# A change to a kernel

A Trainium2 kernel in raw Bass. Each change is traced through the code before it is run; then its result is given, and at the end why.

## The inputs

From the reference program:

~~~python
D_MODEL = 2048
BATCH = 1
SEQ = 1024
DEPTH = 1
DEC_BATCH = 1
DEC_SEQ = 64
PAST_LEN = 256
CHUNK = 64
E_POOL = 1024
N_POOL_GROUPS = 4
POOL_GROUP = E_POOL // N_POOL_GROUPS
POOL_WINDOWS = (2, 4, 8, 16)
POOL_BUF = max(POOL_WINDOWS) - 1
E_CONV = 1024
CONV_WIDTH = 3
CONV_BUF = CONV_WIDTH - 1
SPLIT_SIZES = (E_POOL, E_POOL, E_CONV, E_CONV, E_CONV, E_CONV, D_MODEL, D_MODEL)
IN_COLS = sum(SPLIT_SIZES)
SPLIT_IDX = tuple(int(i) for i in np.cumsum(SPLIT_SIZES)[:-1])
EPS = 1e-6
kernel_name = 'hybrid_pool_shortconv_gated_stream_step'
_drawn_inputs = setup_inputs
def setup_inputs(seed: int = 0) -> dict:
    key = jax.random.key(seed)
    ks = jax.random.split(key, 14)
    f32 = jnp.float32
    return {
        'x_prompt': jax.random.normal(ks[0], (BATCH, SEQ, D_MODEL), f32),
        'x_sample': jax.random.normal(ks[1], (DEC_BATCH, DEC_SEQ, D_MODEL), f32),
        'state_pool': jax.random.normal(ks[2], (DEPTH, DEC_BATCH, POOL_BUF, E_POOL), f32),
        'state_conv': jax.random.normal(ks[3], (DEPTH, DEC_BATCH, CONV_BUF, E_CONV), f32),
        'norm_g': 1.0 + 0.02 * jax.random.normal(ks[4], (DEPTH, D_MODEL), f32),
        'w_in': jax.random.normal(ks[5], (DEPTH, D_MODEL, IN_COLS), f32) * D_MODEL ** -0.5,
        'b_gate': 0.02 * jax.random.normal(ks[6], (DEPTH, 2 * D_MODEL), f32),
        'w_pool_mix': jax.random.normal(ks[7], (DEPTH, N_POOL_GROUPS, POOL_GROUP, POOL_GROUP), f32) * POOL_GROUP ** -0.5,
        'pool_scale': 1.0 + 0.02 * jax.random.normal(ks[8], (DEPTH, E_POOL), f32),
        'w_conv': jax.random.normal(ks[9], (DEPTH, CONV_WIDTH, E_CONV), f32) * CONV_WIDTH ** -0.5,
        'w_proj_pool': jax.random.normal(ks[10], (DEPTH, E_POOL, D_MODEL), f32) * E_POOL ** -0.5,
        'w_proj_conv': jax.random.normal(ks[11], (DEPTH, E_CONV, D_MODEL), f32) * E_CONV ** -0.5,
        'w_out': jax.random.normal(ks[12], (DEPTH, D_MODEL, D_MODEL), f32) * D_MODEL ** -0.5,
        'final_norm_g': 1.0 + 0.02 * jax.random.normal(ks[13], (D_MODEL,), f32),
    }
def setup_inputs(seed=0):
    import zlib
    import numpy as np
    out = dict(_drawn_inputs(seed))
    spreads = {}
    factors = {}
    for name, (base, spread) in spreads.items():
        noise = np.random.default_rng([zlib.crc32(name.encode()), seed]).standard_normal(out[name].shape)
        drawn = base * np.exp(spread * noise) if base else spread * noise
        out[name] = __import__('jax').numpy.asarray(drawn.astype(out[name].dtype))
    for name, factor in factors.items():
        out[name] = (out[name] * factor).astype(out[name].dtype)
    return out
~~~

## The kernel

This version passes the check below. Parts that the changes do not touch are left out, as marked.

~~~python
from contextlib import ExitStack
import concourse.bass as bass
from concourse import mybir
F32 = mybir.dt.float32
F32R = mybir.dt.float32r
ALU = mybir.AluOpType
ACT = mybir.ActivationFunctionType
P = 128
EPS = 1e-6
WINDOWS = (2, 4, 8, 16)
def bass_hybrid_stream_step(nc, x_prompt, x_sample, state_pool, state_conv, norm_g, w_in, b_gate,
                            w_pool_mix, pool_scale, w_conv, w_proj_pool, w_proj_conv, w_out,
                            final_norm_g, y_prompt, y_sample, new_pool_prompt, new_conv_prompt,
                            new_pool_sample, new_conv_sample):
    _, SEQ, D = x_prompt.shape
    DEC = x_sample.shape[1]
    E = w_proj_pool.shape[1]
    POOL_BUF = state_pool.shape[2]
    CONV_BUF = state_conv.shape[2]
    TAPS = w_conv.shape[1]
    GROUP = w_pool_mix.shape[2]
    HALO = POOL_BUF + CONV_BUF
    TOK = SEQ + DEC
    TH = TOK // 2
    HC = TH // 2
    A = 6 * P
    AH = A // 2
    B = TOK - A
    TT = -(-TOK // P)
    AT = A // P
    BT = -(-B // P)
    KD = D // P
    KE = E // P
    KQ = 4
    NG = E // GROUP
    R = 4
    assert KD == 4 * KQ and KE == 2 * KQ and NG == len(WINDOWS) and GROUP == 2 * P
    assert TH % 4 == 0 and TOK % P == DEC == BT * P - B
    NQ = 7
    TARGET = ((0, 0), (1, 1), (0, 1), (0, 1), (1, 1), (0, 0), (1, 0))
    XA, ZA, V, BG, CG, ZB, GA = (k * NG for k in range(7))
    GB = GA + 2 * NG
    ORDER, KIND = [], []
# ... lines 44 to 52 left out
    NOUT = D // (2 * P)
    H0, H1, YA, YB, M0, M1 = range(6)
    SIZES = (NIN, NIN, NOUT, NOUT, NOUT, NOUT)
    FIRST = [sum(SIZES[:ph]) for ph in range(7)]
    NP = FIRST[6]
    NS = NQ * NP
    CONV0 = 4 * NG
    GB0 = 8 * NG
    NB = D // P
    def phase(g):
        return max(ph for ph in range(6) if FIRST[ph] <= g)
    def is_partial(g):
        return phase(g) in (H1, M1)
# ... lines 66 to 76 left out
    def ring(g):
# ... lines 78 to 84 stand in the diff
    def is_kept(g):
        return g + 1 in (FIRST[H1], FIRST[M1])
    stored_after, n_stored = {}, [0, 0, 0]
    for g in range(FIRST[M1]):
        ph, j = phase(g), position(g)
# ... lines 90 to 94 left out
        stored_after[g] = n_stored[ring(g)]
    with ExitStack() as ctx:
        def sem(name):
            return ctx.enter_context(nc.semaphore(name))
        def tile(name, shape, dt=F32):
            return ctx.enter_context(nc.sbuf_tensor(name, [P, *shape], dt))
        OPS_B = NQ * KQ * 2 * TH * 4
        PB_B = 2 * TOK * 4
        XE_N = POOL_BUF + SEQ + POOL_BUF + DEC
        U_N = CONV_BUF + SEQ + CONV_BUF + DEC
        XE_B = -(-2 * XE_N * 4 // 32) * 32
        DS_B = 2 * 2 * HC * 4
        PB0 = OPS_B
        XE0 = PB0 + 3 * PB_B
        WS0 = XE0 + XE_B
        DS0 = WS0 + XE_B
# ... lines 111 to 115 left out
        def at(name, offset, shape, dt=F32):
            n = 4
            for k in shape:
                n *= k
            assert offset + n <= ARENA, name
            return nc.alloc_sbuf_tensor_at(name, [P, *shape], dt, offset=base + offset)
        ops = at("ops", 0, [NQ, KQ, 2, TH], F32R)
        ops_raw = [at(f"ops_raw{q}", q * KQ * 2 * TH * 4, [KQ, 2, TH]) for q in range(NQ)]
        pb = [at(f"pb{k}", PB0 + k * PB_B, [2, TOK]) for k in range(3)]
# ... lines 125 to 131 left out
        u = at("u", XE0, [2, U_N])
        zb_sig = at("zb_sig", XE0, [2, TOK])
        cv = at("cv", WS0, [2, U_N - CONV_BUF])
# ... lines 135 to 144 stand in the diff
        vec_rows = at("vec_rows", TT * D * 4 + KE * TOK * 4 + D * 4, [P])
        state_rows = at("state_rows", TT * D * 4 + KE * TOK * 4 + D * 4 + P * 4, [E])
        h0raw = at("h0raw", PB0, [KE, TOK])
# ... lines 148 to 168 left out
        ident = tile("ident", [P])
        NVEC = 2 * KD + KE + TAPS * KE
        vec = tile("vec", [NVEC])
        state = tile("state", [KE, HALO])
# ... lines 173 to 179 left out
        sums_a = tile("sums_a", [AT, NOUT])
        sums_b = tile("sums_b", [BT, NB])
        part = nc.dram_tensor("part", (NIN, P, 2 * TOK), F32, kind="Internal").ap()
# ... lines 183 to 192 stand in the diff
        flat = [b[:, :, :].rearrange("p b n -> p (b n)") for b in ps]
        def bank(s):
            g, q = divmod(s, NQ)
            chain, other, third = g % 2, 1 - g % 2, 2
# ... lines 197 to 211 left out
        def operand(ph):
            return (ops, ops_raw) if ph < M0 else (opm, opm_raw)
        V_B, V_S, V_W = 0, 2 * KD, 2 * KD + KE
# ... lines 215 to 221 left out
        def f32(a):
            return a.bitcast(F32)
        ident_made = sem("ident_made")
        const_set = sem("const_set")
        rows_landed = sem("rows_landed")
        setup_turned = sem("setup_turned")
        setup_copied = sem("setup_copied")
        g_landed = sem("g_landed")
        x_landed = [sem(f"x_landed{t}") for t in range(TT)]
# ... lines 231 to 233 left out
        x_scaled = sem("x_scaled")
# ... lines 235 to 240 stand in the diff
        s_made = sem("s_made")
        w_hi = sem("w_hi")
        w_lo = sem("w_lo")
        product_done = sem("product_done")
        act_drained = sem("act_drained")
        dve_drained = sem("dve_drained")
        ops_hi = sem("ops_hi")
        ops_lo = sem("ops_lo")
        ops_landed = [sem(f"ops_landed{k}") for k in range(NQ)]
        tb_landed = sem("tb_landed")
        tb_made = sem("tb_made")
        tb_stored = sem("tb_stored")
        pb_landed = [sem(f"pb_landed{k}") for k in range(3)]
        pb_stored = [sem(f"pb_stored{k}") for k in range(3)]
# ... lines 255 to 266 left out
        ya_made = sem("ya_made")
# ... lines 268 to 274 left out
        yb_made = sem("yb_made")
# ... lines 276 to 279 left out
        merged = sem("merged")
# ... lines 281 to 305 left out
        def weights_of(g, h):
            ph, j = phase(g), position(g)
# ... lines 308 to 315 stand in the diff
            return raw_pair(2 * g + h)[:, :, c * P:(c + 1) * P]
        def sb_of(g, q):
            return sb[:, (4 * g + q - 1) % 3, :].rearrange("p (kt c) -> p kt c", c=P)
        def prep_source(n):
            if n >= NS:
                cb, kq = divmod(n - NS, 4)
# ... lines 322 to 332 left out
        def x_rows(t):
            return x_prompt[0, t * P:(t + 1) * P, :] if t < SEQ // P else x_sample[0]
        def y_rows(t):
            return y_prompt[0, t * P:(t + 1) * P, :] if t < SEQ // P else y_sample[0]
# ... lines 337 to 358 stand in the diff
            stored_before[g] = seen[ring(g)]
            seen[ring(g)] = stored_after[g]
# ... lines 361 to 365 left out
        def where(kind, i):
            return FIRST[H1] + [j for j in range(NIN) if KIND[j] == kind][i]
        def wait_product_drained(eng, s):
            if s in act_count:
# ... lines 370 to 375 stand in the diff
                if m >= 2 * NP + 2 * NB:
# ... lines 377 to 392 left out
            def load_partial(g):
# ... lines 394 to 410 left out
                else:
# ... lines 412 to 415 left out
                    own = FIRST[M0] + j - 1
                    sp.wait_ge(pb_stored[ring(own)], stored_after[own])
# ... lines 418 to 449 stand in the diff
                    sp.wait_ge(pb_stored[2], stored_before_gates)
# ... lines 451 to 465 left out
            def load_mix(i):
# ... lines 467 to 470 left out
                sp.dma_start(mix_raw[:, :, :], w_pool_mix[0, i].rearrange("(kt p) d -> p kt d", p=P)) \
                    .then_inc(mix_landed, 16)
            def load_x_columns(j):
# ... lines 474 to 480 stand in the diff
                src = x_prompt[0, 0:A, j * 2 * P:(j + 1) * 2 * P].rearrange("(t p) c -> p t c", p=P)
                sp.dma_start(xcol[k][:, :, :], src).then_inc(xcol_landed[k], 16)
            def load_last_tokens(c):
                if c == 0:
                    for k in range(2):
                        sp.wait_ge(pb_stored[k], stored_before[FIRST[M0] + k])
# ... lines 487 to 493 stand in the diff
                sp.wait_ge(product_done, NS - NQ + 2)
                for t in range(BT):
                    sp.dma_start(res[0:rows(AT + t), t, :], x_rows(AT + t)).then_inc(res_landed, 16)
            def load_final(t):
                if t < 2:
                    for k in range(2):
                        sp.wait_ge(spilled[k], 16 * (NOUT // 2))
# ... lines 501 to 515 stand in the diff
            for s in range(NS):
                g, q = divmod(s, NQ)
# ... lines 518 to 526 left out
                if ph in (YA, YB) and q < 2:
                    load_gate((ph - YA) * NOUT + j, q)
                    if ph == YB:
# ... lines 530 to 541 stand in the diff
                    load_final_g()
# ... lines 543 to 557 left out
        def _(pool):
# ... lines 559 to 571 left out
            for t in range(TT):
                r = rows(t)
                pool.wait_ge(var_made, t + 1)
                nc.gpsimd.tensor_tensor(rstd[0:r, t:t + 1], var[0:r, t:t + 1], power[0:r, t:t + 1], ALU.pow) \
# ... lines 576 to 588 stand in the diff
                        wait_product_drained(pool, NQ * g + q)
            def store_pair(g):
                ph, j, k = phase(g), position(g), ring(g)
                if is_kept(g):
                    return
                if ph == H0:
                    whole_pair(g)
                    pool.dma_start(part[j], out_tile(g)[:, :, :].rearrange("p c t -> p (c t)")).then_inc(pb_stored[k], 16)
                if ph == H1 and KIND[j] == "gate":
# ... lines 598 to 624 stand in the diff
                    pool.dma_start(part_m[j], out_tile(g)[:, :, :].rearrange("p c t -> p (c t)")) \
                        .then_inc(pb_stored[k], 16)
                if ph == M1:
                    pool.wait_ge(summed, 2 * j + 2)
                    pool.dma_start(spill[:, j * 2 * P:(j + 1) * 2 * P].rearrange("(t p) c -> p t c", p=P),
                                   xcol[j % 2][:, :, :]).then_inc(spilled[j % 2], 16)
            def store_states():
                pool.wait_ge(states_copied, 1)
                r = 0
                for dst in (new_pool_prompt, new_pool_sample, new_conv_prompt, new_conv_sample):
                    n = dst.shape[2]
                    pool.dma_start(dst[0, 0], so[r:r + n, :]).then_inc(states_stored, 16)
                    r += n
# ... lines 638 to 654 stand in the diff
            for t in range(AT):
# ... lines 656 to 663 left out
        def _(pe):
            def product(s):
# ... lines 666 to 669 left out
                if j == 0:
# ... lines 671 to 677 stand in the diff
                    wait_product_drained(pe, s - 2 if g == FIRST[M0] else s - 5)
# ... lines 679 to 683 left out
                t, _ = operand(ph)
                for kt in range(KQ):
                    for w, half in ((hi, 0), (hi, 1), (lo, 0)):
                        for c in banks:
                            k = c - banks[0]
                            mm = nc.tensor.matmul(ps[b][:, c, 0:n], w[:, s % R, kt * P:(kt + 1) * P],
# ... lines 690 to 692 left out
                mm.then_inc(product_done, 1)
            def turn(t):
                r = rows(t)
# ... lines 696 to 705 stand in the diff
                    mm.then_inc(x_turned, 1)
# ... lines 707 to 733 left out
            def turn_last(cb):
# ... lines 735 to 738 left out
                for t in range(BT):
                    r = rows(AT + t)
                    mm = nc.tensor.transpose(flat[2 + cb % 2][0:r, t * P:(t + 1) * P],
# ... lines 742 to 754 stand in the diff
                ph, j = phase(g), g - FIRST[phase(g)]
                if ph == H1 and j < CONV0 and j % 4 == 3 and q >= 3:
# ... lines 757 to 785 left out
        def _(act):
# ... lines 787 to 797 left out
            def drain(s):
                g, q = divmod(s, NQ)
                if s not in act_count:
# ... lines 801 to 807 stand in the diff
                        act.wait_ge(ops_lo, NQ)
                act.wait_ge(product_done, s + 1)
                nc.scalar.copy(target(s), psum(s)).then_inc(act_drained, 1)
# ... lines 811 to 817 stand in the diff
                    act.wait_ge(h0_copied, TURNED_0)
                if o == 3:
                    act.wait_ge(h0_copied, TT)
# ... lines 821 to 832 left out
            def input_post(j, q):
# ... lines 834 to 845 left out
                if j < CONV0:
                    if r == 0 and q == 1:
# ... lines 848 to 854 stand in the diff
                    if r == 1 and q == 0:
                        act.wait_ge(dve_drained, dve_count[NQ * (FIRST[H1] + j - 1) + 6])
# ... lines 857 to 907 left out
            for t in range(0, TT, 2):
# ... lines 909 to 919 stand in the diff
                if t > 0:
                    act.wait_ge(row_squared, t)
# ... lines 922 to 933 stand in the diff
                if s > 0:
# ... lines 935 to 947 left out
                if ph == M1 and 2 <= j < 2 + KQ and q == 1:
                    c = j - 2
# ... lines 950 to 959 stand in the diff
                if kq == 0 and cb > 0:
                    act.wait_ge(product_done, n)
# ... lines 962 to 980 left out
        def _(dve):
# ... lines 982 to 1032 left out
                    nc.vector.tensor_tensor(target(s), target(s), psum(s), ALU.add).then_inc(dve_drained, 1)
# ... lines 1034 to 1045 stand in the diff
            def first_operand_lo(o):
                dve.wait_ge(ops_hi, o + 1)
                if o in (1, 2):
# ... lines 1049 to 1073 stand in the diff
                c, k = divmod(k, i + 2)
                if c == 0 and k == 0:
                    dve.wait_ge(halo_set, 2 * i + 2)
# ... lines 1077 to 1082 stand in the diff
                src = xe[:, c, :] if k == 0 else ws[:, (k - 1) % 2, :]
                if k > 0:
                    dve.wait_ge(window_step, steps[0])
                if k <= i:
                    nc.vector.tensor_tensor(ws[:, k % 2, 2 * n - 1:XE_N], src[:, 2 * n - 1:XE_N],
                                            src[:, n - 1:XE_N - n], ALU.add).then_inc(window_step, 1)
                    steps[0] += 1
                else:
                    head = src[:, POOL_BUF:2 * POOL_BUF]
                    nc.vector.tensor_tensor(head, head, ratio[:, i, :], ALU.mult).then_inc(window_step, 1)
                    steps[0] += 1
                    dve.wait_ge(window_step, steps[0])
                    dve.wait_ge(pool_tails, 2 * i + 2)
                    own = xe[:, c, POOL_BUF:XE_N]
                    nc.vector.scalar_tensor_tensor(own, src[:, POOL_BUF:XE_N], 1.0 / w, own, ALU.mult, ALU.subtract) \
                        .then_inc(diff_made, 1)
# ... lines 1099 to 1144 left out
            def conv_out(i, c):
# ... lines 1146 to 1151 left out
                each.then_inc(yb_made, 1)
# ... lines 1153 to 1160 stand in the diff
                            .then_inc(mix_w_lo, 1)
# ... lines 1162 to 1212 left out
            def scale_last(cb):
# ... lines 1214 to 1217 left out
                own = res[:, 0:BT - 1, cols]
                g = fin_g[:, cols].rearrange("p (a n) -> p a n", a=1).broadcast_to([P, BT - 1, P])
# ... lines 1220 to 1229 stand in the diff
                src = flat[(2 * t + 1) % 4].rearrange("p (k n) -> p k n", n=P)[:, :, 0:r]
                nc.vector.tensor_copy(h1raw[:, :, t * P:t * P + r], src).then_inc(h1_copied, 1)
# ... lines 1232 to 1238 left out
            for t in range(TT):
                r = rows(t)
                if t + 1 < TT:
                    variance(t + 1)
# ... lines 1243 to 1258 stand in the diff
                g, q = divmod(s, NQ)
                ph, j = phase(g), g - FIRST[phase(g)]
# ... lines 1261 to 1264 left out
                if g == 0 and q < 6:
                    first_operand_lo(q + 1)
                    if q in (0, 2):
# ... lines 1268 to 1275 stand in the diff
                    merge(g - 1, 1)
                if ph == M1 and j > 0 and q in (2, 3):
                    sum_columns(j - 1, q - 2)
                if ph == M1 and 2 <= j < 2 + KQ and q == 5:
                    c = j - 2
                    kts = slice(c * KQ, (c + 1) * KQ)
# ... lines 1282 to 1291 stand in the diff
                split_lo(n + R - 1)
                if cb == 0 and kq in (1, 2):
# ... lines 1294 to 1340 left out
    depth, _, pool_buf, e_pool = inputs['state_pool'].shape
# ... lines 1342 to 1345 left out
    for i, shape in enumerate(outs):
# ... lines 1347 to 1350 left out
~~~

## The check

Each version is built for the chip and then run in the instruction-level simulator with its race detector on. The run must end, and the outputs must be finite and agree with the reference within bounds. A version can fail by a data race, a semaphore race, a deadlock, NaN or inf, wrong values, a read of memory that it has not written, or a refusal by the build. The simulator fills memory that was never written with NaN and refuses most reads of bytes that still belong to an earlier tile.

## Change 1, to the kernel above

~~~diff
--- before.py
+++ after.py
@@ -78,7 +78,7 @@
         ph = phase(g)
         if ph in (H0, H1):
             return (g - (ph == H1)) % 3
-        return (g - FIRST[ph] + (ph == M1)) % 2
+        return (g - FIRST[ph] + (ph in (YA, YB, M1))) % 2
     def position(g):
         ph = phase(g)
         return (g - FIRST[ph] + (ph in (H0, M0))) % SIZES[ph]
@@ -135,10 +135,11 @@
         gate = [at(f"gate{c}", PB0 + 2 * PB_B + c * TOK * 4, [TOK]) for c in range(2)]
         ma = [at(f"ma{c}", DS0 + c * TOK * 4, [TOK]) for c in range(2)]
         so = at("so", DS0, [E])
-        tb_in = {ph: at(f"tb_in{ph}", XE0 if ph < M1 else WS0, [4, TH if ph < M0 else AH])
-                 for ph in (H1, YA, YB, M0, M1)}
-        tb_out = {ph: at(f"tb_out{ph}", WS0 if ph < M1 else DS0, [4, TH if ph < M0 else AH])
-                  for ph in (H1, YA, YB, M0, M1)}
+        tb_in = at("tb_in", XE0, [4, TH])
+        ts = {ph: at(f"ts{ph}", WS0, [4, TH if ph < M0 else AH]) for ph in (H1, YA, YB, M0, M1)}
+        waiting = {ph: [at(f"waiting{ph}_{k}", place, [KQ, TH if ph < M0 else AH]) for k, place in enumerate(places)]
+                   for ph, places in ((H1, (XE0, WS0)), (YA, (XE0, WS0)), (YB, (XE0, WS0)), (M0, (XE0,)),
+                                      (M1, (WS0, DS0)))}
         xn = at("xn", 0, [TT, D])
         h1raw = at("h1raw", TT * D * 4, [KE, TOK])
         gbc = at("gbc", TT * D * 4 + KE * TOK * 4, [D])
@@ -183,10 +184,8 @@
         part_m = nc.dram_tensor("part_m", (NOUT, P, 2 * A), F32, kind="Internal").ap()
         gates = nc.dram_tensor("gates", (4 * NG, P, 2, TOK), F32, kind="Internal").ap()
         part_a = nc.dram_tensor("part_a", (NOUT, P, 2, TOK), F32, kind="Internal").ap()
-        rawq = {ph: nc.dram_tensor(f"rawq{ph}", (P, 4, KQ, TH if ph < M0 else AH), F32, kind="Internal").ap()
-                for ph in (H1, YA, YB, M0, M1)}
-        sumq = {ph: nc.dram_tensor(f"sumq{ph}", (P, 4, KQ, TH if ph < M0 else AH), F32, kind="Internal").ap()
-                for ph in (H1, YA, YB, M0, M1)}
+        opq = {ph: nc.dram_tensor(f"opq{ph}", (P, 8, KQ, TH if ph < M0 else AH), F32, kind="Internal").ap()
+               for ph in (H1, YA, YB, M0, M1)}
         raw_b = nc.dram_tensor("raw_b", (P, KD, B), F32, kind="Internal").ap()
         spill = nc.dram_tensor("spill", (A, D), F32, kind="Internal").ap()
         ps = [ctx.enter_context(nc.psum_tensor(f"ps{b}", [P, 2, 512], F32)) for b in range(4)]
@@ -235,6 +234,7 @@
         x_turned = sem("x_turned")
         h0_copied = sem("h0_copied")
         h1_copied = sem("h1_copied")
+        h1_shared = sem("h1_shared")
         h1_stored = sem("h1_stored")
         t_made = sem("t_made")
         raw_landed = [sem(f"raw_landed{k}") for k in range(3)]
@@ -308,8 +308,7 @@
             w, k0, c = {H0: lambda: (w_in, 0, ORDER[j]), H1: lambda: (w_in, E, ORDER[j]),
                         YA: lambda: (w_proj_pool, 0, j), YB: lambda: (w_proj_conv, 0, j),
                         M0: lambda: (w_out, 0, j), M1: lambda: (w_out, E, j)}[ph]()
-            rows = slice(k0 + h * KQ * P, k0 + (h + 1) * KQ * P)
-            return w[0, rows, c * 2 * P:(c + 1) * 2 * P].rearrange("(kt p) c -> p kt c", p=P)
+            return w[0, k0:k0 + E, c * 2 * P:(c + 1) * 2 * P].rearrange("(kt h p) c -> h p kt c", h=2, p=P)[h]
         def raw_pair(m):
             return raw[:, m % 3, :].rearrange("p (kt c) -> p kt c", c=2 * P)
         def raw_block(g, c, h):
@@ -337,22 +336,27 @@
         def rows(t):
             return P if t < SEQ // P else DEC
         block = ctx.enter_context(nc.Block())
-        BUILD = [(NQ * (FIRST[H0] + 4 + k) + 3, H1, k) for k in range(KQ)]
-        BUILD += [(NQ * (FIRST[H1] + GB0 + 1) + 2 + 5 * k, (YA, YB)[k // KQ], k % KQ) for k in range(2 * KQ)]
-        BUILD += [(NQ * (FIRST[YB] + 5) + 4 * k, M0, k) for k in range(KQ)]
-        BUILD += [(NQ * (FIRST[M0] + 2 + k) + 3, M1, k) for k in range(KQ)]
-        BUILD_AT = {s: e for e, (s, _, _) in enumerate(BUILD)}
-        BUILD_LOAD_AT = {max(s - 3, BUILD[e - 1][0] + 1 if e > 0 else 0): e for e, (s, _, _) in enumerate(BUILD)}
-        BUILT = {ph: sum(p <= ph for _, p, _ in BUILD) for ph in range(6)}
-        SOURCE = ((0, 0), (1, 0), (1, 1), (0, 3), (1, 2), (0, 2), (1, 3))
-        HI_LAG, LO_LAG = 4, 5
-        B11, B12 = h0raw[:, 0:KQ, 0:TH], h0raw[:, 0:KQ, TH:TOK]
-        B21, B22 = h0raw[:, KQ:KE, 0:TH], h0raw[:, KQ:KE, TH:TOK]
+        SUMS = [(NQ * (FIRST[H0] + 4 + k) + 3, H1, k) for k in range(KQ)]
+        SUMS += [(NQ * (FIRST[H1] + 4 * (k + 1)), YA, k) for k in range(KQ)]
+        SUMS += [(NQ * (FIRST[H1] + CONV0 + 4 * (k + 1)) + 4, YB, k) for k in range(KQ)]
+        SUMS += [(NQ * (FIRST[YB] + k + 1) + 1, (M0, M1)[k // KQ], k % KQ) for k in range(NOUT)]
+        SUMS_AT = {s: e for e, (s, _, _) in enumerate(SUMS)}
+        SUMMED = {ph: sum(p <= ph for _, p, _ in SUMS) for ph in range(6)}
+        SOURCE = (0, 4, 5, 3, 6, 2, 7)
+        def rounded_at(ph, o):
+            return NQ * (FIRST[ph] - 1) + o + (1 if o < len(waiting[ph]) else 4)
+        ROUNDED = {rounded_at(ph, o): (ph, o) for ph in range(H1, 6) for o in range(NQ)}
+        SPLIT = {rounded_at(ph, o) + 1: (ph, o) for ph in range(H1, 6) for o in range(NQ)}
+        h0_half = h0raw[:, :, :].rearrange("p (kt h) n -> p h kt n", h=2)
+        h1_half = h1raw[:, :, :].rearrange("p (kt h) n -> p h kt n", h=2)
+        B11, B12 = h0_half[:, 0, :, 0:TH], h0_half[:, 0, :, TH:TOK]
+        B21, B22 = h0_half[:, 1, :, 0:TH], h0_half[:, 1, :, TH:TOK]
         T1, T2, T3, T4 = ops_raw[1][:, :, 1, :], ops_raw[2][:, :, 1, :], B12, t4[:, :, :]
         FIRST_SUMS = ((T1, B12, B11), (T2, B22, T1), (T4, B21, T2), (T3, B22, B12))
         FIRST_SOURCE = (B11, T1, T2, B22, T3, B21, T4)
         MADE = {1: 1, 2: 2, 6: 3, 4: 4}
         TURNED_0 = -(-TH // P)
+        SETUP, SHARED = 4, 4
         stored_before = {}
         seen = [0, 0, 0]
         for g in range(FIRST[M1]):
@@ -370,6 +374,12 @@
                 eng.wait_ge(act_drained, act_count[s])
             else:
                 eng.wait_ge(dve_drained, dve_count[s])
+        def wait_second_copied(eng, n):
+            if n <= SHARED:
+                eng.wait_ge(h1_copied, n)
+            else:
+                eng.wait_ge(h1_copied, SHARED)
+                eng.wait_ge(h1_shared, n - SHARED)
         @block.sync
         def _(sp):
             def load_weights(m):
@@ -418,32 +428,40 @@
                     sp.dma_start(pbm[ring(g)][:, :, :].rearrange("p c t -> p (c t)"), part_m[j]) \
                         .then_inc(pb_landed[ring(g)], 16)
             def load_operand(ph, o):
-                if o == 0:
-                    sp.wait_ge(tb_stored, 16 * BUILT[ph])
-                sp.wait_ge(product_done, NQ * (FIRST[ph] - 1) + o + 1)
-                kind, i = SOURCE[o]
-                sp.dma_start(operand(ph)[1][o][:, :, 1, :], (sumq if kind else rawq)[ph][:, i, :, :]) \
-                    .then_inc(ops_landed[o], 16)
-            def load_build(e):
-                _, ph, kt = BUILD[e]
+                if o < len(waiting[ph]):
+                    if o == 0:
+                        sp.wait_ge(tb_stored, 16 * SUMMED[ph])
+                    if ph == YA:
+                        for i in range(NG if o == 0 else 0):
+                            w = where("za", i)
+                            sp.wait_ge(pb_stored[ring(w)], stored_after[w])
+                        sp.wait_ge(yb_made, 2 * NG)
+                        sp.wait_ge(tb_stored, 16 * SUMMED[YB])
+                    if ph == YB:
+                        for i in range(NG if o == 0 else 0):
+                            w = where("zb", i)
+                            sp.wait_ge(pb_stored[ring(w)], stored_after[w])
+                        sp.wait_ge(ops_lo, NQ * YA + o + 1)
+                    if ph in (M0, M1):
+                        for i in range(KQ if o == 0 else 0):
+                            w = FIRST[YB] + (ph - M0) * KQ + i
+                            sp.wait_ge(pb_stored[ring(w)], stored_after[w])
+                        if ph == M0:
+                            sp.wait_ge(ops_lo, NQ * YB + 1)
+                        if o == 1:
+                            sp.wait_ge(merged, 2 * NOUT)
+                    dst = waiting[ph][o][:, :, :]
+                else:
+                    sp.wait_ge(product_done, NQ * (FIRST[ph] - 1) + o + 1)
+                    dst = operand(ph)[1][o][:, :, 1, :]
+                sp.dma_start(dst, opq[ph][:, SOURCE[o], :, :]).then_inc(ops_landed[o], 16)
+            def load_blocks(kt):
                 if kt == 0:
-                    if ph == H1:
-                        sp.wait_ge(h1_stored, 64)
-                        sp.wait_ge(ops_lo, NQ)
-                    for i in range(NG if ph in (YA, YB) else 0):
-                        w = where("za" if ph == YA else "zb", i)
-                        sp.wait_ge(pb_stored[ring(w)], stored_after[w])
-                    if ph == YA:
-                        sp.wait_ge(yb_made, 2 * NG)
-                    if ph in (M0, M1):
-                        for k in range(NOUT // 2):
-                            w = FIRST[YB] + (ph - M0) * NOUT // 2 + k
-                            sp.wait_ge(pb_stored[ring(w)], stored_after[w])
-                    if ph == M1:
-                        sp.wait_ge(tb_stored, 16 * BUILT[M0])
-                if e > 0:
-                    sp.wait_ge(tb_made, 4 * e)
-                sp.dma_start(tb_in[ph][:, :, :], rawq[ph][:, :, kt, :]).then_inc(tb_landed, 16)
+                    sp.wait_ge(h1_stored, 64)
+                    sp.wait_ge(ops_lo, NQ)
+                else:
+                    sp.wait_ge(tb_made, 4 * kt)
+                sp.dma_start(tb_in[:, :, :], opq[H1][:, 0:4, kt, :]).then_inc(tb_landed, 16)
             def load_gate(k, c):
                 i = 2 * k + c
                 if i < 2:
@@ -474,7 +492,7 @@
                 k = j % 2
                 if j < 2:
                     sp.wait_ge(gated, 4 * NOUT)
-                    sp.wait_ge(tb_stored, 16 * BUILT[M1])
+                    sp.wait_ge(ops_lo, NQ * M1 + 2)
                 else:
                     sp.wait_ge(spilled[k], 16 * (j // 2))
                     sp.wait_ge(squared, AT * (j - 1))
@@ -487,7 +505,7 @@
                 sp.dma_start(opb_raw[c][:, :, 1, :], raw_b[:, c * KQ:(c + 1) * KQ, :]) \
                     .then_inc(opb_landed[c], 16)
             def load_final_g():
-                sp.wait_ge(tb_made, 4 * BUILT[M1])
+                sp.wait_ge(ops_lo, NQ * M1 + 2)
                 sp.dma_start(fin_g[:, :], final_norm_g.rearrange("(a d) -> a d", a=1).broadcast_to([P, D])) \
                     .then_inc(fin_g_landed, 16)
             def load_last_rows():
@@ -501,15 +519,15 @@
                 else:
                     sp.wait_ge(fin_stored[t % 2], 16 * (t // 2))
                 sp.dma_start(fin[t % 2][:, :], spill[t * P:(t + 1) * P, :]).then_inc(fin_landed[t % 2], 16)
-            for r, src in ((V_B, b_gate[0].rearrange("(r c) -> r c", c=P)),
-                           (V_S, pool_scale[0].rearrange("(r c) -> r c", c=P)),
-                           (V_W, w_conv[0].rearrange("w (r c) -> (w r) c", c=P))):
-                sp.dma_start(vec_rows[r:r + src.shape[0], :], src).then_inc(rows_landed, 16)
-            sp.dma_start(state_rows[0:POOL_BUF, :], state_pool[0, 0]).then_inc(rows_landed, 16)
-            sp.dma_start(state_rows[POOL_BUF:HALO, :], state_conv[0, 0]).then_inc(rows_landed, 16)
-            for t in range(TT):
-                if t % 2 == 1:
-                    sp.dma_start(xn[0:rows(t), t, :], x_rows(t)).then_inc(x_landed[t], 16)
+            for t in range(1, TT, 2):
+                sp.dma_start(xn[0:rows(t), t, :], x_rows(t)).then_inc(x_landed[t], 16)
+                if t == 1:
+                    for r, src in ((V_B, b_gate[0].rearrange("(r c) -> r c", c=P)),
+                                   (V_S, pool_scale[0].rearrange("(r c) -> r c", c=P)),
+                                   (V_W, w_conv[0].rearrange("w (r c) -> (w r) c", c=P))):
+                        sp.dma_start(vec_rows[r:r + src.shape[0], :], src).then_inc(rows_landed, 16)
+                    sp.dma_start(state_rows[0:POOL_BUF, :], state_pool[0, 0]).then_inc(rows_landed, 16)
+                    sp.dma_start(state_rows[POOL_BUF:HALO, :], state_conv[0, 0]).then_inc(rows_landed, 16)
                 if t == 5:
                     for m in range(3):
                         load_weights(m)
@@ -530,12 +548,15 @@
                         load_first_branch(j, q)
                 if q == 4:
                     load_weights(2 * g + 4)
-                if ph < M1 and g + 1 == FIRST[ph + 1] and q > 0:
+                if ph < M1 and g + 2 == FIRST[ph + 1] and q == 5:
+                    for o in range(len(waiting[ph + 1])):
+                        load_operand(ph + 1, o)
+                if ph < M1 and g + 1 == FIRST[ph + 1] and q > len(waiting[ph + 1]):
                     load_operand(ph + 1, q - 1)
                 if H0 < ph and j == 0 and q == 0:
                     load_operand(ph, NQ - 1)
-                if s in BUILD_LOAD_AT:
-                    load_build(BUILD_LOAD_AT[s])
+                if ph == H0 and 4 <= g < 4 + KQ and q == 0:
+                    load_blocks(g - 4)
                 if ph == M1 and q == 2 and j < KQ:
                     load_last_tokens(j)
                 if ph == M1 and q == 2 and j == KQ:
@@ -576,13 +597,19 @@
                     .then_inc(rstd_made, 1)
             for i in (0, 2, 1, 3):
                 kq, th = divmod(i, 2)
-                pool.wait_ge(h1_copied, TT if th == 1 else TURNED_0)
-                pool.dma_start(rawq[H1][:, i, :, :], h1raw[:, kq * KQ:(kq + 1) * KQ, th * TH:(th + 1) * TH]) \
-                    .then_inc(h1_stored, 16)
-            def store_build(e):
-                _, ph, kt = BUILD[e]
+                wait_second_copied(pool, TT if th == 1 else TURNED_0)
+                pool.dma_start(opq[H1][:, i, :, :], h1_half[:, kq, :, th * TH:(th + 1) * TH]).then_inc(h1_stored, 16)
+            def store_sums(e):
+                _, ph, kt = SUMS[e]
                 pool.wait_ge(tb_made, 4 * e + 4)
-                pool.dma_start(sumq[ph][:, :, kt, :], tb_out[ph][:, :, :]).then_inc(tb_stored, 16)
+                pool.dma_start(opq[ph][:, 4:8, kt, :], ts[ph][:, :, :]).then_inc(tb_stored, 16)
+            def store_blocks(g, ph, kt):
+                n = TH if ph < M0 else AH
+                own = pb[ring(g)]
+                pool.dma_start(opq[ph][:, 0, kt, :], own[:, 0, 0:n]).then_inc(pb_stored[ring(g)], 16)
+                store_sums([(p, k) for _, p, k in SUMS].index((ph, kt)))
+                pool.dma_start(opq[ph][:, 2:4, kt, :], own[:, 1, 0:2 * n].rearrange("p (b n) -> p b n", n=n)) \
+                    .then_inc(pb_stored[ring(g)], 16)
             def whole_pair(g):
                 for q in range(NQ):
                     if q >= 3:
@@ -598,27 +625,20 @@
                     i = ORDER[j] - GA
                     pool.wait_ge(gate_made, 2 * [x for x in range(NIN) if KIND[x] == "gate"].index(j) + 2)
                     pool.dma_start(gates[i], pb[k][:, :, :]).then_inc(pb_stored[k], 16)
-                if ph == H1 and KIND[j] in ("za", "zb"):
-                    if KIND[j] == "za":
-                        i = ORDER[j] - ZA
-                        pool.wait_ge(ya_made, 4 * i + 4)
-                    else:
-                        i = ORDER[j] - ZB
-                        pool.wait_ge(yb_made, 2 * i + 2)
-                    kq, kt = divmod(2 * i, KQ)
-                    for th in range(2):
-                        pool.dma_start(rawq[YA if KIND[j] == "za" else YB][:, 2 * kq + th, kt:kt + 2, :],
-                                       pb[k][:, :, th * TH:(th + 1) * TH]).then_inc(pb_stored[k], 16)
+                if ph == H1 and KIND[j] == "za":
+                    i = ORDER[j] - ZA
+                    pool.wait_ge(ya_made, 4 * i + 4)
+                    store_blocks(g, YA, i)
+                if ph == H1 and KIND[j] == "zb":
+                    i = ORDER[j] - ZB
+                    pool.wait_ge(yb_made, 2 * i + 2)
+                    store_blocks(g, YB, i)
                 if ph == YA:
                     pool.wait_ge(gated, 2 * j + 2)
                     pool.dma_start(part_a[j], pb[k][:, :, :]).then_inc(pb_stored[k], 16)
                 if ph == YB:
                     pool.wait_ge(merged, 2 * j + 2)
-                    kh, kt = divmod(2 * j, KE)
-                    kq, kt = divmod(kt, KQ)
-                    for th in range(2):
-                        pool.dma_start(rawq[M0 + kh][:, 2 * kq + th, kt:kt + 2, :],
-                                       pb[k][:, :, th * AH:(th + 1) * AH]).then_inc(pb_stored[k], 16)
+                    store_blocks(g, (M0, M1)[j // KQ], j % KQ)
                     pool.dma_start(raw_b[:, 2 * j:2 * j + 2, :], pb[k][:, :, A:TOK]).then_inc(pb_stored[k], 16)
                 if ph == M0:
                     whole_pair(g)
@@ -638,17 +658,17 @@
             for s in range(NS):
                 g, q = divmod(s, NQ)
                 ph, j = phase(g), g - FIRST[phase(g)]
-                if q == 0:
-                    if ph == H1 and CONV0 < j <= GB0 and (j - CONV0) % 4 == 0:
+                if q == 0 and g > 0:
+                    if not (phase(g - 1) == H1 and KIND[g - 1 - FIRST[H1]] in ("za", "zb")):
                         store_pair(g - 1)
-                    if g > 0 and not (phase(g - 1) == H1 and KIND[g - 1 - FIRST[H1]] in ("za", "zb")):
-                        store_pair(g - 1)
-                    if ph == H1 and j < CONV0 and j % 4 == 3:
-                        store_pair(g - 1)
+                    if ph == H1 and 0 < j <= CONV0 and j % 4 == 0:
+                        store_pair(g - 2)
                     if ph == YA and j == 1:
                         store_states()
-                if s in BUILD_AT:
-                    store_build(BUILD_AT[s])
+                if q == 4 and ph == H1 and CONV0 < j <= GB0 and (j - CONV0) % 4 == 0:
+                    store_pair(g - 1)
+                if s - 2 in SUMS_AT and ph == H0:
+                    store_sums(SUMS_AT[s - 2])
             store_pair(NP - 1)
             pool.wait_ge(norm_step, 2)
             nc.gpsimd.tensor_tensor(rstd[:, 0:AT], var[:, 0:AT], power[:, 0:AT], ALU.pow).then_inc(norm_step, 1)
@@ -671,7 +691,7 @@
                     pe.wait_ge(ops_lo, NQ * ph + q + 1)
                 if s == 0:
                     pe.wait_ge(h0_copied, TT)
-                    pe.wait_ge(h1_copied, TT)
+                    wait_second_copied(pe, TT)
                 elif q == 0 and g > 0:
                     wait_product_drained(pe, s - 2)
                 elif q == 1 and g > 0:
@@ -696,10 +716,12 @@
                 pe.wait_ge(x_scaled, t + 1)
                 for a in range(2):
                     b = (2 * t + a) % 4
-                    if t == 0:
+                    if t == SETUP:
                         pe.wait_ge(setup_copied, 2)
-                    if t >= 2:
-                        pe.wait_ge((h0_copied, h1_copied)[a], t - 1)
+                    if t >= 2 and a == 0:
+                        pe.wait_ge(h0_copied, t - 1)
+                    if t >= 2 and a == 1:
+                        wait_second_copied(pe, t - 1)
                     for k in range(KE):
                         mm = nc.tensor.transpose(flat[b][:, k * P:k * P + r],
                                                  xn[0:r, t, (a * KE + k) * P:(a * KE + k + 1) * P], ident[0:r, 0:r])
@@ -742,13 +764,16 @@
                                              ob[:, cb % 2, t * P:t * P + r], ident[:, :])
                 mm.then_inc(b_turned, 1)
             pe.wait_ge(ident_made, 2)
-            pe.wait_ge(rows_landed, 80)
-            nc.tensor.transpose(flat[0][:, 0:NVEC], vec_rows[0:NVEC, :], ident[0:NVEC, 0:NVEC]).then_inc(setup_turned, 1)
-            for k in range(KE):
-                mm = nc.tensor.transpose(flat[0][:, 512 + 32 * k:512 + 32 * k + HALO],
-                                         state_rows[0:HALO, k * P:(k + 1) * P], ident[0:HALO, 0:HALO])
-            mm.then_inc(setup_turned, 1)
             for t in range(TT):
+                if t == SETUP:
+                    pe.wait_ge(rows_landed, 80)
+                    pe.wait_ge(h0_copied, SETUP - 1)
+                    nc.tensor.transpose(flat[0][:, 0:NVEC], vec_rows[0:NVEC, :], ident[0:NVEC, 0:NVEC]) \
+                        .then_inc(setup_turned, 1)
+                    for k in range(KE):
+                        mm = nc.tensor.transpose(flat[0][:, 512 + 32 * k:512 + 32 * k + HALO],
+                                                 state_rows[0:HALO, k * P:(k + 1) * P], ident[0:HALO, 0:HALO])
+                    mm.then_inc(setup_turned, 1)
                 turn(t)
             for s in range(NS):
                 g, q = divmod(s, NQ)
@@ -801,7 +826,7 @@
                     return
                 if q == 0:
                     if g == FIRST[M0]:
-                        act.wait_ge(tb_made, 4 * BUILT[M0])
+                        act.wait_ge(ops_lo, NQ * M0 + 1)
                     elif stored_before[g] > 0:
                         act.wait_ge(pb_stored[ring(g)], stored_before[g])
                     if 0 < g < 3:
@@ -811,7 +836,9 @@
             def operand_hi(ph, o):
                 t, t_raw = operand(ph)
                 act.wait_ge(ops_landed[o], 16 * ph)
-                nc.scalar.copy(t[:, o, :, 0, :], t_raw[o][:, :, 1, :]).then_inc(ops_hi, 1)
+                act.wait_ge(product_done, NQ * (FIRST[ph] - 1) + o + 1)
+                src = waiting[ph][o][:, :, :] if o < len(waiting[ph]) else t_raw[o][:, :, 1, :]
+                nc.scalar.copy(t[:, o, :, 0, :], src).then_inc(ops_hi, 1)
             def first_operand_hi(o):
                 if o == 0:
                     act.wait_ge(x_turned, 2 * TURNED_0)
@@ -848,7 +875,7 @@
                         if i > 0:
                             act.wait_ge(ds_lo, 4 * i)
                         else:
-                            act.wait_ge(tb_made, 4 * BUILT[H1])
+                            act.wait_ge(ops_lo, NQ * H1 + 1)
                         nc.scalar.copy(xe[:, :, 0:POOL_BUF], zero[:, :, :]).then_inc(halo_set, 1)
                         nc.scalar.copy(xe[:, :, POOL_BUF + SEQ:2 * POOL_BUF + SEQ],
                                        state[:, 2 * i:2 * i + 2, 0:POOL_BUF]).then_inc(halo_set, 1)
@@ -909,11 +936,15 @@
                 act.dma_start(xn[0:rows(t), t, :], x_rows(t)).then_inc(x_landed[t], 16)
                 if t == 0:
                     act.dma_start(gbc[:, :], norm_g.broadcast_to([P, D])).then_inc(g_landed, 16)
-            def copy_first(t):
+            def copy_turned(t):
                 r = rows(t)
                 act.wait_ge(x_turned, 2 * t + 1)
                 src = flat[2 * t % 4].rearrange("p (k n) -> p k n", n=P)[:, :, 0:r]
                 nc.scalar.copy(h0raw[:, :, t * P:t * P + r], src).then_inc(h0_copied, 1)
+                if t >= SHARED:
+                    act.wait_ge(x_turned, 2 * t + 2)
+                    src = flat[(2 * t + 1) % 4].rearrange("p (k n) -> p k n", n=P)[:, :, 0:r]
+                    nc.scalar.copy(h1raw[:, :, t * P:t * P + r], src).then_inc(h1_shared, 1)
             for t in range(TT):
                 r = rows(t)
                 act.wait_ge(x_landed[t], 16)
@@ -922,12 +953,12 @@
                 nc.scalar.activation(junk[0:r, :], xn[0:r, t, :], ACT.Square, accum_out=ssq[0:r, t:t + 1]) \
                     .then_inc(row_squared, 1)
                 if t > 1:
-                    copy_first(t - 2)
-            copy_first(TT - 2)
+                    copy_turned(t - 2)
+            copy_turned(TT - 2)
             first_operand_hi(0)
             for n in range(R - 1):
                 split_hi(n)
-            copy_first(TT - 1)
+            copy_turned(TT - 1)
             for s in range(NS):
                 g, q = divmod(s, NQ)
                 ph, j = phase(g), g - FIRST[phase(g)]
@@ -950,10 +981,8 @@
                     act.wait_ge(opb_landed[c], 16)
                     nc.scalar.copy(opb[:, c * KQ:(c + 1) * KQ, 0, :], opb_raw[c][:, :, 1, :]) \
                         .then_inc(opb_hi, 1)
-                if ph < M1 and g + 1 == FIRST[ph + 1] and q >= HI_LAG:
-                    operand_hi(ph + 1, q - HI_LAG)
-                if H0 < ph and j == 0 and q < HI_LAG:
-                    operand_hi(ph, q + NQ - HI_LAG)
+                if s in ROUNDED:
+                    operand_hi(*ROUNDED[s])
             for n in range(NS, NW):
                 cb, kq = divmod(n - NS, 4)
                 split_hi(n + R - 1)
@@ -1034,12 +1063,13 @@
             def operand_lo(ph, o):
                 t, t_raw = operand(ph)
                 dve.wait_ge(ops_hi, NQ * ph + o + 1)
-                nc.vector.tensor_tensor(t[:, o, :, 1, :], t_raw[o][:, :, 1, :], f32(t[:, o, :, 0, :]), ALU.subtract) \
-                    .then_inc(ops_lo, 1)
+                src = waiting[ph][o][:, :, :] if o < len(waiting[ph]) else t_raw[o][:, :, 1, :]
+                nc.vector.tensor_tensor(t[:, o, :, 1, :], src, f32(t[:, o, :, 0, :]), ALU.subtract).then_inc(ops_lo, 1)
             def first_operand_sum(k):
                 dst, one, other = FIRST_SUMS[k]
                 if k == 0:
                     dve.wait_ge(h0_copied, TT)
+                    dve.wait_ge(x_turned, 2 * TT)
                 if k in (1, 2):
                     dve.wait_ge(t_made, k)
                 nc.vector.tensor_tensor(dst, one, other, ALU.subtract).then_inc(t_made, 1)
@@ -1049,25 +1079,37 @@
                     dve.wait_ge(t_made, o + 1)
                 nc.vector.tensor_tensor(ops[:, o, :, 1, :], FIRST_SOURCE[o], f32(ops[:, o, :, 0, :]), ALU.subtract) \
                     .then_inc(ops_lo, 1)
-            def build(e):
-                _, ph, _ = BUILD[e]
-                src, dst = tb_in[ph], tb_out[ph]
-                dve.wait_ge(tb_landed, 16 * e + 16)
-                if e > 0:
-                    dve.wait_ge(tb_stored, 16 * e)
-                else:
-                    dve.wait_ge(ops_lo, NQ)
-                if ph == M1:
-                    dve.wait_ge(merged, 2 * NOUT)
-                for k, (d, a, b) in enumerate(((dst[:, 0, :], src[:, 1, :], src[:, 0, :]),
-                                               (dst[:, 2, :], src[:, 3, :], src[:, 1, :]),
-                                               (dst[:, 1, :], src[:, 3, :], dst[:, 0, :]),
-                                               (dst[:, 3, :], src[:, 2, :], dst[:, 1, :]))):
+            def block_sums(e, steps):
+                _, ph, kt = SUMS[e]
+                n, dst = TH if ph < M0 else AH, ts[ph]
+                if ph == H1:
+                    src = [tb_in[:, i, :] for i in range(4)]
+                else:
+                    own = pb[ring(where("za" if ph == YA else "zb", kt) if ph < M0 else FIRST[YB] + (ph - M0) * KQ + kt)]
+                    src = [own[:, i // 2, i % 2 * n:(i % 2 + 1) * n] for i in range(4)]
+                if 0 in steps:
+                    if e > 0:
+                        dve.wait_ge(tb_stored, 16 * e)
+                    if ph == H1:
+                        dve.wait_ge(tb_landed, 16 * kt + 16)
+                    if ph == YA:
+                        dve.wait_ge(ya_made, 4 * kt + 4)
+                    if ph == YB:
+                        dve.wait_ge(yb_made, 2 * kt + 2)
+                    if ph in (M0, M1):
+                        dve.wait_ge(merged, 2 * ((ph - M0) * KQ + kt) + 2)
+                        dve.wait_ge(ops_lo, NQ * YB + 2)
+                for k, (d, one, other) in enumerate(((dst[:, 0, :], src[1], src[0]),
+                                                     (dst[:, 2, :], src[3], src[1]),
+                                                     (dst[:, 1, :], src[3], dst[:, 0, :]),
+                                                     (dst[:, 3, :], src[2], dst[:, 1, :]))):
+                    if k not in steps:
+                        continue
                     if k == 2:
                         dve.wait_ge(tb_made, 4 * e + 1)
                     if k == 3:
                         dve.wait_ge(tb_made, 4 * e + 3)
-                    nc.vector.tensor_tensor(d, a, b, ALU.subtract).then_inc(tb_made, 1)
+                    nc.vector.tensor_tensor(d, one, other, ALU.subtract).then_inc(tb_made, 1)
             steps = [0]
             def window(i, k):
                 w = WINDOWS[i]
@@ -1077,6 +1119,9 @@
                     dve.wait_ge(dve_drained, dve_count[NQ * (FIRST[H1] + 4 * i) + 6])
                     if i > 0:
                         dve.wait_ge(za_gated, 2 * i)
+                        dve.wait_ge(tb_stored, 16 * (SUMMED[H1] + i))
+                    else:
+                        dve.wait_ge(ops_lo, NQ * H1 + 2)
                 if c == 1 and k == 0:
                     dve.wait_ge(diff_made, 2 * i + 1)
                 n = 1 << k
@@ -1153,8 +1198,8 @@
             def input_post(j, q):
                 i, r = divmod(j, 4)
                 if j < CONV0:
-                    if r in (1, 2) and (r - 1) * NQ + q < 2 * (i + 2):
-                        window(i, (r - 1) * NQ + q)
+                    if r in (1, 2) and 0 <= (r - 1) * NQ + q - 2 < 2 * (i + 2):
+                        window(i, (r - 1) * NQ + q - 2)
                     if r == 2 and q == 1:
                         dve.wait_ge(mix_w_hi, i + 1)
                         nc.vector.tensor_tensor(mix_lo[:, :, :], mix_raw[:, :, :], f32(mix_hi[:, :, :]), ALU.subtract) \
@@ -1220,10 +1265,6 @@
                 nc.vector.tensor_tensor(own, own, g, ALU.mult).then_inc(b_scaled, 1)
                 own = res[0:DEC, BT - 1, cols]
                 nc.vector.tensor_tensor(own, own, fin_g[0:DEC, cols], ALU.mult).then_inc(b_scaled, 1)
-            dve.wait_ge(setup_turned, 2)
-            nc.vector.tensor_copy(vec[:, :], flat[0][:, 0:NVEC]).then_inc(setup_copied, 1)
-            nc.vector.tensor_copy(state[:, :, :], flat[0][:, 512:512 + 32 * KE].rearrange(
-                "p (j n) -> p j n", n=32)[:, :, 0:HALO]).then_inc(setup_copied, 1)
             def copy_second(t):
                 r = rows(t)
                 dve.wait_ge(x_turned, 2 * t + 2)
@@ -1243,16 +1284,19 @@
                 dve.wait_ge(rstd_made, t + 1)
                 nc.vector.scalar_tensor_tensor(xn[0:r, t, :], xn[0:r, t, :], rstd[0:r, t:t + 1], gbc[0:r, :],
                                                ALU.mult, ALU.mult).then_inc(x_scaled, 1)
-                if t > 1:
+                if 1 < t < SHARED + 2:
                     copy_second(t - 2)
-            copy_second(TT - 2)
+                if t == SETUP:
+                    dve.wait_ge(setup_turned, 2)
+                    nc.vector.tensor_copy(vec[:, :], flat[0][:, 0:NVEC]).then_inc(setup_copied, 1)
+                    nc.vector.tensor_copy(state[:, :, :], flat[0][:, 512:512 + 32 * KE].rearrange(
+                        "p (j n) -> p j n", n=32)[:, :, 0:HALO]).then_inc(setup_copied, 1)
             weight_sum(1)
             first_operand_lo(0)
             for n in range(R - 1):
                 split_lo(n)
                 if n + 2 < R:
                     weight_sum(n + 2)
-            copy_second(TT - 1)
             first_operand_sum(0)
             first_operand_sum(1)
             for s in range(NS):
@@ -1268,8 +1312,10 @@
                         first_operand_sum(q // 2 + 2)
                 if ph == H1:
                     input_post(j, q)
-                if s in BUILD_AT:
-                    build(BUILD_AT[s])
+                if s in SUMS_AT:
+                    block_sums(SUMS_AT[s], (0, 1))
+                if s - 1 in SUMS_AT:
+                    block_sums(SUMS_AT[s - 1], (2, 3))
                 if ph in (YA, YB) and q == 6:
                     merge(g, 0)
                 if q == 0 and g > 0 and phase(g - 1) in (YA, YB):
@@ -1282,10 +1328,8 @@
                     dve.wait_ge(opb_hi, c + 1)
                     nc.vector.tensor_tensor(opb[:, kts, 1, :], opb_raw[c][:, :, 1, :], f32(opb[:, kts, 0, :]),
                                             ALU.subtract).then_inc(opb_lo, 1)
-                if ph < M1 and g + 1 == FIRST[ph + 1] and q >= LO_LAG:
-                    operand_lo(ph + 1, q - LO_LAG)
-                if H0 < ph and j == 0 and q < LO_LAG:
-                    operand_lo(ph, q + NQ - LO_LAG)
+                if s in SPLIT:
+                    operand_lo(*SPLIT[s])
             drain(NS - 1)
             for n in range(NS, NW):
                 cb, kq = divmod(n - NS, 4)
~~~

### Trace

1. The hunks in order.
   - `ring(g)`: YA and YB now take the +1 parity that M1 had.
   - `tb_in` becomes one tile at XE0. `tb_out` becomes `ts[ph]` at WS0. `waiting[ph]` names tiles at XE0, WS0 and DS0.
   - DRAM `rawq` and `sumq` merge into `opq` with 8 slots.
   - New semaphore `h1_shared`.
   - Weights use an interleaved K split (`kt h p`), and `h0_half`/`h1_half` match it.
   - `BUILD` becomes `SUMS`; the lag constants become `ROUNDED` and `SPLIT`.
   - sp: `load_operand`, `load_blocks`, the waits in `load_x_columns` and `load_final_g`, and the order of setup loads.
   - pool: `store_sums`, `store_blocks` and their call sites.
   - pe: setup transposes move to t == 4.
   - act: `copy_turned` shares second-half copies; `operand_hi` and the `drain` and halo waits change.
   - dve: `block_sums`, `window` waits and shift, setup copy move, `operand_lo`.

2. Sizes. D=2048, E=1024, TOK=1088, TH=544, A=768, AH=384, NG=4, KQ=4, NOUT=8, NIN=32, NQ=7. FIRST = 0, 32, 64, 72, 80, 88; NP=96. `waiting` H1/YA/YB tiles take 4·544·4 = 8704 B. XE_N = 15+1024+15+64 = 1118, so XE_B = ceil(8944/32)·32 = 8960. 8704 fits the XE0 and WS0 slots. In M0 and M1 a tile is 4·384·4 = 6144 B. DS_B = 2·2·272·4 = 4352, so DS0+6144 runs past DS0+DS_B; the old `tb_outM1` had the same shape [4, AH] at DS0, and `ma` reaches DS0+8704. No space is added.

3. K split. `w[0, k0:k0+E]` has 1024 rows, `(kt h p)` with h=2, p=128, kt=4: half h holds row blocks 2kt+h. `h0_half[:, h, kt]` = h0raw[:, 2kt+h]. For za pair i, channels are blocks 2i and 2i+1, so kt=i and h=c. `store_blocks` puts `own[:,0,0:n]` in slot 0 and `own[:,1]` halves in slots 2 and 3. Slot 1 (half 0, second token half) is not stored; SOURCE = (0,4,5,3,6,2,7) does not load 1. For H1 the four slots are stored by `for i in (0,2,1,3)`, and `load_blocks` reads 0:4. This closes. The `part`-style slice `own[:, 1, 0:2*n]` for M phases covers 0:768, right.

4. Do the sums agree? Old: sum0 = src1−src0, sum2 = src3−src1, sum1 = src3−sum0, sum3 = src2−sum1, in `sumq`, now slots 4..7. Old SOURCE maps (1,0)→4, (1,1)→5, (0,3)→3, (1,2)→6, (0,2)→2, (1,3)→7. The same list.

5. SUMS order against program order. H1 entries: s = 7(4+k)+3, g 4..7. YA: s = 7(32+4(k+1)), g = 36, 40, 44, 48. YB: CONV0=16, g = 52, 56, 60, 64, at q=4. M: g = 72+k+1 = 73..80, q=1. Ascending, so e is monotone and `tb_made` = 4e+4 holds. The last YB entry is at g=64, q=4, phase YA; the last M entry at g=80, q=1.

6. Does the YB k=3 sum at g=64 come before YB data is needed? `load_operand(YA, 0)` is issued at g=62, q=5 (g+2 == 64). It waits `yb_made >= 2*NG` = 8 and `tb_stored >= 16*SUMMED[YB]` = 16·12. The twelfth store is `store_sums` of YB k=3, needing `block_sums` (dve at s = 7·64+4). dve must therefore reach g=64, q=4 before sp passes g=62. At g=64, dve needs products of g=64, which need YA operands loaded by `load_operand(YA, ·)`. A cycle looks possible; the entry must be checked against GB0.

7. Is GB0 = 8·NG = 32 the length of H1, or is NIN larger? SPLIT_SIZES sum to 6·1024+2·2048 = 10240 columns, so the pairs of 256 number 40. The 32 in step 2 is wrong: GA = 6·4 = 24 pairs, GB = 24+8 = 32, then 8 more, total 40. Thus NIN=40, CONV0=16, GB0=32, FIRST = 0, 40, 80, 88, 96, 104; NP=112. SUMS: H1 at g 4..7; YA at g = 44, 48, 52, 56, q=0; YB at g = 60, 64, 68, 72, q=4; M at g = 89..96, q=1. YA starts at 80, so the last YB sum at g=72 precedes the sp load at g=78. The cycle dissolves.

8. Last M sum: k=7 at g = 88+8 = 96, q=1, phase M0, is for M1. `load_operand(M0, 0)` at g=94, q=5 waits `tb_stored >= 16*SUMMED[M0]` = 16·16, whose last entry (M0,3) is at g=92, q=1. dve steps 2,3 follow at s+1. pool `store_blocks` for (M0,3) runs in `store_pair(91)` at pool g=92, q=0. No loop. For M1, `load_operand(M1,0)` at g=102. Fine.

9. Who protects `waiting` M0 at XE0 and `ts[M0]` at WS0 against YB's waiting tiles? `load_operand(M0,0)` waits `ops_lo >= NQ*YB+1` = 22, past YB operand 0's subtract (the reader of XE0). `block_sums` for M waits `ops_lo >= NQ*YB+2` = 23, past the WS0 reader. Both close. M0 has one waiting tile since WS0 still holds the `ts` of M0/M1. M1 uses WS0 and DS0: o=0 waits `tb_stored` 16·20, all sums out; o=1 waits `merged >= 16`, the last `ma` reader.

10. YB waiting loads at g=86: `ops_lo >= 7*2+o+1`, YA o reader finished. YA waiting: `yb_made` 8 and `tb_stored` through YB, so XE0 (`zb_sig`, `u`) and WS0 are quit. H1 waiting at XE0: g=38, q=5, waits `tb_stored` 64; then tb_in was read by the DVE sums before the store. WS0 `ts` was stored. Closed.

11. rounded_at: o=0 gives 7(FIRST−1)+1, o=1 +2, o≥2 gives o+4: 6..10. For M0, o=1 gives +5. ACT at s then `operand_hi` waits `product_done >= 7(FIRST−1)+o+1`, so ops slot o is free. Is the ACT queue blocked by it? Loads for o=2..5 are issued by sp at g=FIRST−1, q=o+1, and for o=6 at g=FIRST, q=0, each needing the product o. No backward dependence. SPLIT follows one slot later: o=6 gives s = 7·FIRST+4, and `product` for q=6 waits `ops_lo`. dve at FIRST q=4 must not wait on drains beyond its own place; drains printed wait `product_done` s+1 of earlier slots. Fine.

12. In-loop order on ACT for M0: `drain` with g == FIRST[M0], q=0 waits `ops_lo >= NQ*M0+1` = 29, the M0 o=0 split (dve at s = 7·95+2). dve there awaits `ops_hi` from ACT at 7·95+1. Earlier, passes. This guards pbm over XE0, whose reader is o=0.

13. H1 halo: ACT waits `ops_lo >= 8` at j=r=1, q=0; dve `window` k=0 waits `ops_lo >= 9`. The window now starts two q later: i=3 has 2·5 = 10 steps, shifts to 2..11 of 14. `window` i>0 waits `tb_stored >= 16*(4+i)`: i=1 needs entry YA 0 (g=44, q=0 and q=1 on dve). The window at i=1 is on g = 40+5, q=2. Pool stores `store_pair(g−2)` at j=4, q=0: pair za i=0 sits at g = 42 if za is at r=2 or so, consistent with g−2. `store_blocks` then waits `tb_made`, from dve at g=44 q=1. Ends.

14. xe and ws use: does `ts[YA]` at WS0 written at dve g=44 q=0 collide with ws readers? ws reads occur in dve's own window, finished by `diff_made`; `block_sums` waits `ya_made >= 4kt+4`, a later link through the mix. For YB, `cv` sits at WS0; `block_sums` waits `yb_made`, produced by `conv_out` ending. The next `cv` write for i+1 must wait for the store of `ts[YB]` i. Where is `cv` written: left out, in lines 857-907 or 1099-1144, which the diff does not alter.

15. Follow that. The YB sum i is at g = 60+4i, q=4, 5; its store reads WS0 from pool thereafter. Conv group i+1 covers j = 20+4i.., g = 60+4i..; its `cv` write comes after products of that group drain, perhaps at r=1 or later. Old code had no WS0 DMA in that span: the YA/YB builds came after GB0. `window` gained a `tb_stored` wait for exactly this, and the conv code gained none. Yet dve's `block_sums` wait `tb_stored >= 16*e` only before the next sum. Does any unchanged conv wait reach the store? `pb_stored` does: `store_blocks` for zb i issues `store_sums` between its two `pb_stored` DMAs. SP waits for `pb_stored[ring(g)]` before it loads the pair three later on that ring; the DMA of the sums is not counted in `pb_stored`, and the Trainium skill says DMA completion is not FIFO per issuing engine. Whether the second `pb_stored` completion implies the sums landed: no.

16. Likewise ring 0..2 of pb: `block_sums` reads `own` pb of zb i at g=60+4i q=4,5. za/zb pairs: overwritten at ring +3, guarded by `pb_stored`, and the second `pb_stored` DMA is issued after `tb_made` 4e+4, so pb reads are done. This closes. `stored_after` counts (two per za/zb) sit in left-out lines and the count stays two DMAs.

17. So is `cv` over `ts[YB]` a race? `cv` for i+1 would be written in `conv_out`-side steps in group i+1. The write's placement and its waits are left out; the new wait on `tb_stored` could be absent there because the diff prints none. Similarly `u` and `zb_sig` at XE0 have no DMA. Timing: a race detector needs an ordering, and the semaphore that the `ts` store increments is `tb_stored`, whose waiters in the span are `block_sums` on dve and sp later. If cv's first write is ACT or dve, neither waits `tb_stored` for entry 8+i until dve's `block_sums` of e=9+i, at g = 64+4i. The cv i+1 write must precede `yb_made` 2(i+1)+2, which that sum itself waits for only after its `tb_stored` wait; the cv write came earlier in dve order. So no printed line orders it. The same holds for the last YA sum (g=56) and the first `cv`: no `tb_stored >= 16*8` appears before the conv group's writes.

18. Setup: the transposes at t=4 use flat[0] after `h0_copied >= 3` (t=2 copied); t=3 uses banks 2, 3. `turn(4)` waits `setup_copied` 2; dve copies at its t=4, after `copy_second(2)`, and `x_scaled` 5 precedes. ACT t≥4 copies h1; `wait_second_copied` totals 4+5 = 9 = TT. `x_turned` reaches 18. Closed.

19. Weighing. Phases, sums and waits for operands line up. The riskiest place is `ts[YA]`/`ts[YB]` at WS0 being read by the store DMA while `cv` (WS0) of the next conv group is written; `window` received a `tb_stored` wait, the conv writer received none in the diff. The forecast is a data race, with the remaining chance that the unprinted conv lines order it.

Verdict before the run: it fails with a data race (chance of passing: 36 in 100).

### Result

The version passed the check.

## Why change 1 passed

A near version failed with a data race:

~~~text
RaceCondition: Single-core race (core 0)
WRITE(pb2_59) without proper synchronization with prior op READ(pb2_59) which is DVE instruction #723, but this WRITE is only synchronized with DVE instructions through #722. The current op is SDMA packets on HWDGE queue of SP (qSPDynamicHW) engines 0,1,2,3,4,5,6,7,8,9,10,11,12,13,14,15 (#117 on engine 0).
Prior Instruction I-27588 : DVE TensorTensor wait:S[ya_made]>=4 out=[dt.float32@ts2_77_set:[[2176, 128], [1, 544]]] in=[dt.float32@pb2_59_set+544:[[2176, 128], [1, 544]], dt.float32@pb2_59_set:[[2176, 128], [1, 544]]] op=AluOpType.subtract  update:S[tb_made]++1
[cut]
~~~

From that version to this one:

~~~diff
--- before.py
+++ after.py
@@ -608,4 +608,5 @@
                 own = pb[ring(g)]
                 pool.dma_start(opq[ph][:, 0, kt, :], own[:, 0, 0:n]).then_inc(pb_stored[ring(g)], 16)
+                store_sums([(p, k) for _, p, k in SUMS].index((ph, kt)))
                 pool.dma_start(opq[ph][:, 2:4, kt, :], own[:, 1, 0:2 * n].rearrange("p (b n) -> p b n", n=n)) \
                     .then_inc(pb_stored[ring(g)], 16)
@@ -659,13 +660,13 @@
                 ph, j = phase(g), g - FIRST[phase(g)]
                 if q == 0 and g > 0:
+                    if not (phase(g - 1) == H1 and KIND[g - 1 - FIRST[H1]] in ("za", "zb")):
+                        store_pair(g - 1)
                     if ph == H1 and 0 < j <= CONV0 and j % 4 == 0:
                         store_pair(g - 2)
-                    if not (phase(g - 1) == H1 and KIND[g - 1 - FIRST[H1]] in ("za", "zb")):
-                        store_pair(g - 1)
                     if ph == YA and j == 1:
                         store_states()
                 if q == 4 and ph == H1 and CONV0 < j <= GB0 and (j - CONV0) % 4 == 0:
                     store_pair(g - 1)
-                if s - 2 in SUMS_AT:
+                if s - 2 in SUMS_AT and ph == H0:
                     store_sums(SUMS_AT[s - 2])
             store_pair(NP - 1)
~~~

The easiest break is the `pb` pair. `block_sums` now reads a za, zb or YB pair in place, `own = pb[ring(...)]`, while Pool stores the same pair and the ring slot is later refilled (by SP for a za or zb pair) after a wait on `pb_stored`. That semaphore counts DMAs, so it covers the DVE reads only if a counted DMA is issued after them.

In `store_blocks` the first DMA of `own` needs no sum. Then `store_sums(...)` runs `pool.wait_ge(tb_made, 4 * e + 4)`, and only then is the `own[:, 1, 0:2 * n]` DMA issued. The slot's full `pb_stored` count therefore implies that all four subtractions have finished.

The near version lacked that call; its `store_sums` came at `s - 2`, after both DMAs. The message names an SP write of `pb2` unordered with DVE #723, which waits `ya_made>=4` and reads `pb2` at offsets 0 and 544: the first subtraction for YA, kt = 0. The pair is 42, (42-1) % 3 = 2; the write is likely the load for pair 45. The deciding rule, from message and code, is that a wait on stores orders only what preceded those stores. The `and ph == H0` condition keeps the moved sums from being stored twice. The exchanged `store_pair` order alone was not run.

On a chip. No chip run of this version is shown, and a pass in the simulator leaves that open.

The trace in hindsight. Step 17 went wrong in what it drew from "So no printed line orders it." It made the `cv` writer the fault while saying that its place and waits are left out. An unprinted wait was in effect taken as missing, because the diff adds none.

Step 15 fed this with "completion is not FIFO per issuing engine". The Trainium skill's DMA page draws that from HWDGE copies that use fewer engines. These stores are issued from Pool, so SWDGE, where the page says all 16 engines post the increment and each is strongly ordered after that engine's earlier writes. A flat "no" was thus not supported: the second `pb_stored` DMA follows `store_sums` on the same queue. Whether the checker credits that order, or a left-out wait protects `cv`, is not shown; the passing run reports no such race.

Step 16 had closed the real risk: "the second `pb_stored` DMA is issued after `tb_made` 4e+4". Step 2's NIN = 32 was wrong, and so were its FIRST and NP and the group numbers that steps 5 and 6 built on them; step 7 corrected these with NIN = 40. Step 13 put ACT's halo wait at "j=r=1, q=0"; the printed code has it under `if r == 0 and q == 1:`, which is still after the split it waits for. The other recounted numbers hold.

To carry over. When a change lets another engine read a buffer whose reuse is gated by a store's semaphore, check that a counted store is issued only after a wait on that reader, or that the refill waits for that reader too. Check for which issuing path a completion caveat is stated before resting a verdict on it, and do not forecast a race from a wait that may stand in left-out lines.
